# A change to a kernel

A Trainium2 kernel in raw Bass. Each change is traced through the code before it is run; then its result is given, and at the end why.

## The inputs

From the reference program:

~~~python
D_MODEL = 1024
BATCH = 1
SEQ = 256
DEPTH = 2
NSA_HEADS = 8
NSA_KV_GROUPS = 2
NSA_HPG = NSA_HEADS // NSA_KV_GROUPS
NSA_HEAD_DIM = 64
NSA_WIDTH = NSA_HEADS * NSA_HEAD_DIM
NSA_KV_WIDTH = NSA_KV_GROUPS * NSA_HEAD_DIM
NSA_N_KV = 6
CMP_BLOCK = 32
CMP_STRIDE = 16
SEL_BLOCK = 64
SEL_TOP_N = 16
WINDOW = 512
NSA_QBLOCK = 64
POOL_WINDOWS = (2, 4, 8, 16)
POOL_GROUPS = len(POOL_WINDOWS)
POOL_WIDTH = D_MODEL - NSA_WIDTH
POOL_GROUP_DIM = POOL_WIDTH // POOL_GROUPS
A_IN = NSA_WIDTH + NSA_N_KV * NSA_KV_WIDTH + 3 * NSA_HEADS + POOL_WIDTH
GLA_HEADS = 4
GLA_KEY_WIDTH = D_MODEL // 2
GLA_VAL_WIDTH = D_MODEL
GLA_DK = GLA_KEY_WIDTH // GLA_HEADS
GLA_DV = GLA_VAL_WIDTH // GLA_HEADS
GLA_GATE_RANK = 16
GLA_TAU = 16.0
GLA_CHUNK = 64
C_IN = 2 * GLA_KEY_WIDTH + 2 * GLA_VAL_WIDTH + GLA_GATE_RANK
D_FF = 4 * D_MODEL
N_EVEN = (DEPTH + 1) // 2
N_ODD = DEPTH // 2
ALPHA = (2 * DEPTH) ** 0.25
BETA = (8 * DEPTH) ** -0.25
LN_EPS = 1e-5
MASK_VALUE = -1e30
DEPTH_2 = 1
def setup_inputs(seed=0):
    out = dict(first_inputs(seed))
    for name, value in second_inputs(seed + 1).items():
        if name != "x":
            out[name + "_2"] = value
    return out
def setup_inputs(seed=0):
    import zlib
    import numpy as np
    out = dict(_drawn_inputs(seed))
    spreads = {}
    factors = {'a_cmp_pos': 8.0,
     'a_cmp_b1': 21.903,
     'c_gate_b': 5.487,
     'dn_norm_g_2': 2.846,
     'sgu_ln_g_2': 6.026,
     'sgu_ln_b_2': 37.303,
     'spatial_b_2': 2.9,
     'router_group_b_2': 6.204,
     'router_expert_b_2': 32.968,
     'ln2_b_2': 2.858}
    for name, (base, spread) in spreads.items():
        noise = np.random.default_rng([zlib.crc32(name.encode()), seed]).standard_normal(out[name].shape)
        drawn = base * np.exp(spread * noise) if base else spread * noise
        out[name] = __import__('jax').numpy.asarray(drawn.astype(out[name].dtype))
    for name, factor in factors.items():
        out[name] = (out[name] * factor).astype(out[name].dtype)
    return out
~~~

## The kernel

This version passes the check below. Parts that the changes do not touch are left out, as marked.

~~~python
from contextlib import ExitStack
import concourse.bass as bass
from concourse import mybir
ALU = mybir.AluOpType
ACT = mybir.ActivationFunctionType
AX = mybir.AxisListType
F32 = mybir.dt.float32
BF16 = mybir.dt.bfloat16
F32R = mybir.dt.float32r
P = 128
T = 256
TT = T // P
D = 1024
KT = D // P
# ... lines 15 to 29 left out
PER_GROUP = NEXP // GROUPS
SLOT_TILES = GROUPS + 1
VECTORS = 16 * 14
SMALL = 16 * 8
FIRST_SMALL = 16 * 3
LEVELS = 7
BASE = 4
SUB = 1 << BASE
SQ = 32
REP = 4
def build(nc, A, out):
    def bc(ap, shape):
        return ap.broadcast_to(shape)
    with ExitStack() as ctx:
        def sb(name, shape, dt=F32):
            return ctx.enter_context(nc.sbuf_tensor(name, shape, dt))
        sems = {}
        def S(name):
            if name not in sems:
                sems[name] = ctx.enter_context(nc.semaphore(name))
            return sems[name]
# ... lines 51 to 56 left out
        x_hi, x_lo = x_both[:, 0], x_both[:, 1]
# ... lines 58 to 61 left out
        ident = sb("ident", [P, P])
# ... lines 63 to 68 left out
        hmask = sb("hmask", [P, 4])
        vec = sb("vec", [P, P])
# ... lines 71 to 83 stand in the diff
        shifts = sb("shifts", [P, GROUPS, GROUPS])
        start_of = sb("start_of", [P, GROUPS], BF16)
# ... lines 86 to 90 left out
        adt = sb("adt", [P, 2, 8])
        st = sb("st", [P, 96])
# ... lines 93 to 100 stand in the diff
        ring_e = sb("ring_e", [P, PIECE + 64])
        with nc.sbuf_tensor("AR", [P, 15500], F32) as AR:
            pass
        expert = sb("expert", [P, 13584], F32R)
        def carve(off, *dims, p=P):
            n = 1
            for d in dims:
                n *= d
            v = AR[0:p, off:off + n]
            if len(dims) == 1:
                return v
# ... lines 112 to 118 stand in the diff
                        ("b3", 8), ("norm_g", 2),
                        ("dn_g", 1), ("sp_b", 8), ("cmp_b1", 2), ("router_g", 8), ("router_b", 8)):
# ... lines 121 to 127 left out
        a_g = carve(2048, TT, 24)
# ... lines 129 to 138 left out
        a_S = carve(5664, 3, BANK)
        a_T = carve(7200, 3, BANK)
        a_m = carve(8736, 64)
        a_ci = carve(8800, 16)
        a_gT = carve(8800, T)
        a_rc = carve(9056, 4, T)
        a_u = [carve(10080 + i * 1088, 4, 16 + T) for i in range(3)]
        a_r = a_rc
        poolw = carve(13344, 4, P)
# ... lines 148 to 161 left out
        c_k3, c_q3 = carve(12288, 4, P), carve(12800, 4, P)
# ... lines 163 to 170 stand in the diff
        s_WT = s_Bl
# ... lines 172 to 187 left out
        s_abT = carve(11276, T)
        xs_hi, xs_lo = (expert[:, o:o + KT * 3 * P].rearrange("p (k n) -> p k n", k=KT) for o in (0, 3072))
        e_y = [(x_hi[:].rearrange("p (t h) n -> p t h n", t=TT)[:, i].rearrange("p h n -> p (h n)"),
                x_lo[:].rearrange("p (t h) n -> p t h n", t=TT)[:, i].rearrange("p h n -> p (h n)")) for i in range(TT)]
# ... lines 192 to 198 stand in the diff
        e_lg = carve(14608, TT, 20)
# ... lines 200 to 208 left out
        def cols(pre, src, c0, n, first=0):
            for i in range(n):
                c = c0 + W * i
                chunks.append(((pre, first + i), [((0, P), src[:, c:c + W].rearrange("(k p) n -> p k n", p=P), (KT, W))]))
        def paired(pre, src, c0, n, first=0):
# ... lines 214 to 216 left out
        def rowsof(pre, src, r0, n, first=0):
# ... lines 218 to 296 left out
        before = []
# ... lines 298 to 303 left out
        for n, (name, parts) in enumerate(chunks):
# ... lines 305 to 319 left out
        def claim(pe, name, bank):
            n = used[bank]
            used[bank] += 1
            use[name] = bank, n
            if n:
                pe.wait_ge(S(f"evac{bank}"), n)
            return PS[:, bank, :]
        def close(ins, name, chunk=None):
            bank, n = use[name]
            ins.then_inc(S(f"full{bank}"), 1)
            pieces_for[name] = reached[0]
            filled_by[name] = len(filled)
            if chunk is not None:
                release[chunk] = f"full{bank}", n + 1
        def full(eng, name):
            bank, n = use[name]
            eng.wait_ge(S(f"full{bank}"), n + 1)
            return PS[:, bank, :]
        def evacuated(ins, name):
            ins.then_inc(S(f"evac{use[name][0]}"), 1)
# ... lines 340 to 348 left out
        def _(pe):
# ... lines 350 to 376 left out
            def products(out, a_hi, a_lo, b_hi, b_lo, first, last):
                mm(out, a_hi, b_hi, start=first, stop=False, skip_group_check=True)
                mm(out, a_hi, b_lo, start=False, stop=False, skip_group_check=True)
                return mm(out, a_lo, b_hi, start=False, stop=last, skip_group_check=True)
# ... lines 381 to 454 left out
            def with_norm(chunk, bank, l):
# ... lines 456 to 458 left out
                def high(m, b):
# ... lines 460 to 462 left out
                    else:
                        pe.wait_ge(S("x_hi"), l + 1)
# ... lines 465 to 486 left out
            def pair_with_norm(pre, i, l):
# ... lines 488 to 497 left out
                def rounded(t, b):
                    if (t, b) == (0, 1):
                        pe.wait_ge(S("x_hi"), l + 1)
# ... lines 501 to 627 left out
            def last_rows(chunks, k0, pre, ready, ln=None, then=None):
# ... lines 629 to 636 left out
                for half in range(2):
                    for i in range(2):
                        if (half, i) == (1, 1) and ln == 4:
                            routed_transposes(0)
                        elif (half, i) == (1, 1) and ln is not None:
# ... lines 642 to 646 left out
                if ln is not None and then is not None:
# ... lines 648 to 651 left out
            def turned(src, pre):
                ps = claim(pe, pre, nxt(4, 8))
                for m in range(2):
                    for t in range(TT):
# ... lines 656 to 672 stand in the diff
                    ps = claim(pe, (pre, j), 2 + j)
                    for k in (2 * j, 2 * j + 1):
                        for t in range(TT):
                            o = (k - 2 * j) * T + t * P
                            ins = nc.tensor.transpose(ps[:, o:o + P], src[:, t, k * P:(k + 1) * P], ident[:])
                    close(ins, (pre, j))
            def norm_transposes(l, t):
                for b in range(2):
                    pe.wait_ge(S("normed"), 2 * (TT * l + t) + b + 1)
                    for e in range(2):
                        ps = claim(pe, (f"nT{l}", t, b, e), 4 + 2 * b + e)
                        for i in range(2):
                            k = 4 * b + 2 * e + i
                            ins = nc.tensor.transpose(ps[:, i * P:(i + 1) * P], res[:, t, k * P:(k + 1) * P], ident[:])
                        close(ins, (f"nT{l}", t, b, e))
            def routed_transposes(t):
                for half in range(2):
                    read_out(pe, ("m4", t, half))
                for b in range(2):
                    ps = claim(pe, ("rT", t, b), 4 + 2 * t + b)
                    for i in range(4):
                        k = 4 * b + i
# ... lines 695 to 710 stand in the diff
                    pe.wait_ge(S("o_split"), TT + 2 + 4 + 4 + 1 + i)
# ... lines 712 to 847 left out
            pe.wait_ge(S("identity"), 1)
# ... lines 849 to 863 left out
            nc.tensor.transpose(ps[:, 0:P], rows, ident[:])
            ins = nc.tensor.transpose(ps[:, P:2 * P], rowc, ident[:])
# ... lines 866 to 876 left out
            close(ins, "ac1")
# ... lines 878 to 884 stand in the diff
            for g in range(2):
                mm(ps[g * 64:g * 64 + 64, 0:15], w2c[:, 0, :], a_g1[:, g * 15:g * 15 + 15], start=True, stop=True, skip_group_check=True)
            for g in range(2):
                ins = mm(ps[:, P + g * 64:P + g * 64 + 64], a_g1v[:, g].rearrange("p i c -> p (i c)"), w2c[:, 1, :], start=True, stop=True, skip_group_check=True)
# ... lines 889 to 897 stand in the diff
            read_out(pe, "ac2")
# ... lines 899 to 907 left out
            def scores(u):
# ... lines 909 to 912 left out
                mm(ps.rearrange("p (h k) -> p h k", h=nh)[:, :, t * P:nk], identb[:], maskb[:].unsqueeze(1).broadcast_to([P, nh, P]),
# ... lines 914 to 943 left out
            for g in range(2):
                for t in range(TT):
                    ins = nc.tensor.transpose(ps[:, (g * TT + t) * P:(g * TT + t + 1) * P], a_pc[:, t, 4 * g:4 * g + 4].rearrange("p h c -> p (h c)"), ident[:])
# ... lines 947 to 950 left out
            for t in range(TT):
                claim(pe, ("o", t), t)
                for g in range(2):
                    for i in range(4):
                        mm(PS[:, t, i * P:(i + 1) * P], a_vc2[:, i, 64 * g:64 * g + P], a_pcT[:, g, t, :],
                           start=(g + i == 0), stop=False, skip_group_check=True)
            for n, u in enumerate(units):
# ... lines 958 to 960 left out
                if n:
# ... lines 962 to 968 stand in the diff
                    ins = mm(ps[:, (g - 2 * j) * T:(g - 2 * j + 1) * T], poolw[:, g, :], a_r[:, g, :], start=True, stop=True)
# ... lines 970 to 991 left out
            advance(steps)
# ... lines 993 to 1003 stand in the diff
                close(ins, ("gz", t))
# ... lines 1005 to 1083 left out
            def head_transposes(what, hb, t, src):
                ps = claim(pe, (what, hb, t), nxt(0, 6))
                for h in range(4):
                    ins = nc.tensor.transpose(ps[:, h * P:(h + 1) * P], src[:, h, t * P:(t + 1) * P], ident[:])
                close(ins, (what, hb, t))
            def each_turned(name, src, t):
                ps = claim(pe, name, nxt(0, 6))
                for h in range(4):
                    ins = nc.tensor.transpose(ps[:, h * P:(h + 1) * P], src[:, t, h, :], ident[:])
                close(ins, name)
            for hb in range(2):
                if hb == 0:
                    turn[0] += 2
# ... lines 1097 to 1103 stand in the diff
                    advance(steps)
                    steps = pair("k", 0, (nxt(), nxt()))
# ... lines 1106 to 1268 left out
            pe.wait_ge(S("router_sums"), 1)
# ... lines 1270 to 1345 left out
        def _(ve):
            v = nc.vector
            steps = [0]
            def after(ins):
                steps[0] += 1
                ins.then_inc(S("vec_step"), 1)
                ve.wait_ge(S("vec_step"), steps[0])
# ... lines 1353 to 1368 left out
            def split_operand(src, k):
                h, lo = flat(o_hi[:, k:k + 2]), flat(o_lo[:, k:k + 2])
                after(v.tensor_copy(h, src))
                v.tensor_tensor(lo, src, h.bitcast(F32), ALU.subtract).then_inc(S("o_split"), 1)
# ... lines 1373 to 1385 left out
            def normalize(t):
                ve.wait_ge(S("deviation"), n_norm[0] * TT + t + 1)
                after(v.reciprocal(st[:, 16 * t + 15:16 * t + 16], st[:, 16 * t + 14:16 * t + 15]))
                for n in range(2):
                    r = res[:, t, n * BANK:(n + 1) * BANK]
                    v.tensor_scalar(r, r, st[:, 16 * t + 12:16 * t + 13], st[:, 16 * t + 15:16 * t + 16], ALU.subtract, ALU.mult).then_inc(S("normed"), 1)
            def low_half(l, t, b):
# ... lines 1393 to 1395 left out
                else:
                    ve.wait_ge(S("x_hi"), l + 1)
                ks, ts = slice(4 * b, 4 * b + 4), slice(t * P, (t + 1) * P)
                v.tensor_tensor(x_lo[:, ks, ts], n_v[:, ks, ts], x_hi[:, ks, ts].bitcast(F32), ALU.subtract).then_inc(S("x_split"), 1)
            def affine_half(l, t, b):
# ... lines 1401 to 1406 left out
                if (t, b) != (0, 1):
                    read_out(ve, (f"nT{l}", t, b, 1))
                    v.tensor_copy(x_hi[:, ks, ts], n_v[:, ks, ts]).then_inc(S("x_hi_vector"), 1)
            def last_norm(l, alpha):
# ... lines 1411 to 1413 left out
                def centred(t):
                    ve.wait_ge(S("variance"), n_norm[0] * TT + t + 1)
                    for n in range(2):
                        r = half(res, t, n)
                        v.scalar_tensor_tensor(r, r, st[:, 16 * t + 12:16 * t + 13], half(gb, 0, n), ALU.subtract, ALU.mult).then_inc(S("centred"), 1)
# ... lines 1419 to 1459 left out
            for g in range(2):
                v.memset(a_kk[64 * g:64 * g + 64, 1 - g], 0.0)
# ... lines 1462 to 1467 stand in the diff
            v.tensor_copy(w_hi[:, 0, halves[0]], ring[:, 0, halves[0]]).then_inc(S("first_hi"), 1)
            for h in range(2):
                for j in (2 * h, 2 * h + 1):
                    ve.wait_ge(S("x0_hi"), j + 1)
                    ps = full(ve, ("xT", j))
                    evacuated(v.tensor_tensor(flat(x_lo[:, 2 * j:2 * j + 2]), ps, flat(x_hi[:, 2 * j:2 * j + 2]).bitcast(F32), ALU.subtract), ("xT", j))
                ve.wait_ge(S("hi_split" if h else "first_hi"), 1)
                v.tensor_tensor(w_lo[:, 0, halves[h]], ring[:, 0, halves[h]], w_hi[:, 0, halves[h]].bitcast(F32), ALU.subtract)\
                    .then_inc(S("pieces_split" if h else "first_lo"), 1)
            pieces[0] = 1
# ... lines 1478 to 1483 stand in the diff
            ps = bank(("acmp", 0), 1).rearrange("p (v n e) -> p v n e", v=2, e=2)
# ... lines 1485 to 1490 left out
            for kv in range(2):
                for h in range(2):
                    ins = v.tensor_tensor(a_kb[:, kv, 8 * h:8 * h + 8], a_k2[:, kv, :, 8 * h:8 * h + 120].rearrange("q g (c p) -> q p g c", p=8),
                                          posc[:, kv, 8 * h:8 * h + 8].unsqueeze(2).unsqueeze(3).broadcast_to([P, 8, 2, NCMP]), ALU.add)
            ins.then_inc(S("cmp_blocks"), 1)
# ... lines 1496 to 1506 stand in the diff
                v.tensor_copy(a_kc[64 * g:64 * g + 64, g], ps[64 * g:64 * g + 64, 0:NCMP])
            v.memset(a_vc[:, :, 1, :], 0.0)
            ve.wait_ge(S("consts"), 1)
            for g in range(2):
                ins = v.tensor_tensor(a_vc[:, :, 2 * g, :], ps[:, P + 64 * g:P + 64 * g + 64].unsqueeze(1).broadcast_to([P, 4, 64]),
                                      hmask[:].unsqueeze(2).broadcast_to([P, 4, 64]), ALU.mult)
            evacuated(ins, "ac2")
            split_ahead(pieces_for["ag"], 2)
            sc = a_sc[:, :, :, 0:NCMP]
            cmx, csum = a_m[:, 0:16].rearrange("p (t h) -> p t h", t=TT), a_m[:, 16:32].rearrange("p (t h) -> p t h", t=TT)
            def over_c(ap):
                return ap.unsqueeze(3).broadcast_to([P, TT, 8, NCMP])
            ps = bank("asc", 1)[:, 0:256].rearrange("p (t h c) -> p t h c", t=TT, h=4)
            for g in range(2):
                ins = v.tensor_tensor(sc[:, :, 4 * g:4 * g + 4], ps[:, :, :, NCMP * g:NCMP * g + NCMP],
                                      cma[:, :, 0:NCMP].unsqueeze(2).broadcast_to([P, TT, 4, NCMP]), ALU.add)
            evacuated(ins, "asc")
            read("asc", 1)
            after(v.tensor_reduce(cmx, sc, AX.X, ALU.max))
            v.tensor_tensor(sc, sc, over_c(cmx), ALU.subtract).then_inc(S("c_shifted"), 1)
            ve.wait_ge(S("c_exp"), 1)
            after(v.tensor_tensor(sc, sc, cmk[:, :, 0:NCMP].unsqueeze(2).broadcast_to([P, TT, 8, NCMP]), ALU.mult))
            after(v.tensor_reduce(csum, sc, AX.X, ALU.add))
            after(v.tensor_scalar(csum, csum, 1e-30, None, ALU.max))
            after(v.reciprocal(csum, csum))
            read("agT", 1)
# ... lines 1533 to 1539 stand in the diff
                nh = 4 if t == 0 else 2
                m = a_m[:, 32 + 8 * (n % 4):32 + 8 * (n % 4) + nh]
# ... lines 1542 to 1544 left out
                v.tensor_reduce(m, ps, AX.X, ALU.max, negate=True).then_inc(S("maxima"), 1)
            def weigh(n):
# ... lines 1547 to 1554 left out
                v.tensor_tensor(s, s, w.unsqueeze(2).broadcast_to([P, nh, nk]), ALU.mult).then_inc(S("probs"), 1)
# ... lines 1556 to 1574 left out
            def feed_forward(l, ln):
                for c in range(NFF):
# ... lines 1577 to 1583 left out
                    else:
                        for m in range(2):
                            ps = bank(((f"f{l}w1", c), m))
                            ve.wait_ge(S("low_part"), 2 * (l * (NFF - 2) + c - 2) + m + 1)
                            ins = v.tensor_tensor(h[:, m * T:(m + 1) * T], ps[:, 0:T], h[:, m * T:(m + 1) * T], ALU.add)
# ... lines 1589 to 1593 left out
                    v.tensor_tensor(lo, h, hi.bitcast(F32), ALU.subtract).then_inc(S("hidden"), 1)
                layer_norm(ln + 1, ALPHA1)
            ve.wait_ge(S("small"), SMALL)
            def over_n(i):
# ... lines 1598 to 1612 stand in the diff
                evacuated(v.scalar_tensor_tensor(c_la[:, t, :], ps, 0.0, c_t1[:, t, :], ALU.min, ALU.subtract), ("gz", t))
# ... lines 1614 to 1616 left out
            for t in range(TT):
                read(("gb", t))
                ts = slice(t * P, (t + 1) * P)
# ... lines 1620 to 1623 left out
            def to_end(c):
                o = c % 2 * CH + CH - 1
                return c_eb[:, c // 2, :, o:o + 1].broadcast_to([P, 4, CH])
# ... lines 1627 to 1658 left out
            feed_forward(1, 2)
# ... lines 1660 to 1666 stand in the diff
            v.tensor_tensor(y_, s_ab[:, :, 0:8], adt[:, 1:2].broadcast_to([P, TT, 8]), ALU.add).then_inc(S("ab_ready"), 1)
# ... lines 1668 to 1670 left out
            v.tensor_scalar(beta, beta, 1.0, None, ALU.add)
            after(v.scalar_tensor_tensor(y_, y_, 0.0, f_kb, ALU.max, ALU.add))
            v.reciprocal(beta, beta)
            v.scalar_tensor_tensor(g_, y_, -1.0, adt[:, 0:1].broadcast_to([P, TT, 8]), ALU.mult, ALU.mult).then_inc(S("dn_gates"), 1)
# ... lines 1675 to 1677 left out
            for i in range(P // SQ):
                d = slice(SQ * i, SQ * (i + 1))
                ins = v.tensor_copy(unit[d], ident[d, d])
            after(ins)
            def gate_rows(hb):
                for t in range(TT):
                    v.tensor_tensor(s_M[:, 4 * t:4 * t + 4], trif[:].unsqueeze(1).broadcast_to([P, 4, P]),
                                    g_[:, t, 4 * hb:4 * hb + 4].unsqueeze(2).broadcast_to([P, 4, P]), ALU.mult).then_inc(S("gate_rows"), 1)
# ... lines 1686 to 1708 left out
            v.tensor_tensor(f_kd, glast, gcum, ALU.subtract).then_inc(S("gate_diff"), 1)
            for hb in range(2):
# ... lines 1711 to 1767 left out
                for j in range(SUB - 1):
# ... lines 1769 to 1771 left out
                    shape = [P, 2, SUB // REP, SUB - 1 - j]
# ... lines 1773 to 1844 left out
            for i in range(4):
# ... lines 1846 to 1850 left out
                v.tensor_tensor(y, y, sg, ALU.add).then_inc(S("y_rows"), 1)
                if i % 2:
                    for j in (i - 1, i):
                        ps = bank(("yT", j)).rearrange("p (k t) -> p k t", k=4)
                        ve.wait_ge(S("y_hi"), j + 1)
                        ks, ts = slice(4 * (j // 2), 4 * (j // 2) + 4), slice(j % 2 * P, (j % 2 + 1) * P)
                        evacuated(v.tensor_tensor(o_lo[:, ks, ts], ps, o_hi[:, ks, ts].bitcast(F32), ALU.subtract), ("yT", j))
                        read_out(ve, ("yT", j))
                        v.memset(cst[:, 2:3], 0.0).then_inc(S("o_split"), 1)
# ... lines 1860 to 1866 stand in the diff
                    b = slice(n * BANK, (n + 1) * BANK)
                    v.scalar_tensor_tensor(xt[:, t, b], res[:, t, b], st[:, 16 * t + 12:16 * t + 13], gb[:, 0, b], ALU.subtract, ALU.mult)\
                        .then_inc(S("r_centred"), 1)
            def scaled(t):
                ve.wait_ge(S("deviation"), n_norm[0] * TT + t + 1)
                after(v.reciprocal(st[:, 16 * t + 15:16 * t + 16], st[:, 16 * t + 14:16 * t + 15]))
                for n in range(2):
                    ve.wait_ge(S("r_centred"), 2 * t + n + 1)
                    x = xt[:, t, n * BANK:(n + 1) * BANK]
                    ins = v.scalar_tensor_tensor(x, x, st[:, 16 * t + 15:16 * t + 16], gb[:, 1, n * BANK:(n + 1) * BANK], ALU.mult, ALU.add)
                ins.then_inc(S("xt_ready"), 1)
            def low_rows(t):
                ve.wait_ge(S("r_hi"), t + 1)
                v.tensor_tensor(r_lo[t], xt[:, t], r_hi[t].bitcast(F32), ALU.subtract).then_inc(S("r_split"), 1)
# ... lines 1881 to 1883 left out
                evacuated(v.scalar_tensor_tensor(e_lg[:, t], ps, st[:, 16 * t + 15:16 * t + 16], w_c[:], ALU.mult, ALU.add), ("rl", t))
# ... lines 1885 to 1921 left out
            v.tensor_reduce(first[:], largest, AX.X, ALU.max).then_inc(S("first_known"), 1)
# ... lines 1923 to 1937 left out
            def low_half(h):
# ... lines 1939 to 1942 left out
                v.tensor_tensor(lo, r, w.bitcast(F32), ALU.subtract).then_inc(S("pieces_split" if h else "first_low"), 1)
# ... lines 1944 to 1954 left out
            v.tensor_tensor(sm(12, 1), sm(10, 1), sm(6, 1), ALU.subtract).then_inc(S("router_arg"), 1)
# ... lines 1956 to 1965 left out
            v.tensor_tensor(e_cl[:, :, 1], sm(8), e_cl[:, :, 0].bitcast(F32), ALU.subtract).then_inc(S("combined"), 1)
# ... lines 1967 to 2011 left out
        def _(act):
            a = nc.scalar.activation
            steps = [0]
            def after(ins):
                steps[0] += 1
                ins.then_inc(S("act_step"), 1)
                act.wait_ge(S("act_step"), steps[0])
            pieces = [0]
            def split_ahead(n, ahead=PARTS - 1):
                while pieces[0] < min(n + ahead, len(split)):
# ... lines 2022 to 2027 left out
                    a(w_hi[:, m % PARTS], ring_at(index[split[m]]), ACT.Copy).then_inc(S("hi_split"), 1)
# ... lines 2029 to 2049 left out
            def direct_half(l, t, b, ahead=0):
                affine_half(l, t, b, x_hi, ahead).then_inc(S("x_hi_direct"), 1)
            def plain_half(l, t, b):
                evacuated(affine_half(l, t, b, n_v), (f"nT{l}", t, b, 0))
            def layer_norm(l, last=False):
# ... lines 2055 to 2057 left out
                if not last:
# ... lines 2059 to 2062 left out
                    a(x_hi[:, 4:8, 0:P], n_v[:, 4:8, 0:P], ACT.Copy).then_inc(S("x_hi"), 1)
# ... lines 2064 to 2072 left out
            for h in range(2):
                for j in (2 * h, 2 * h + 1):
                    ps = full(act, ("xT", j))
                    a(flat(x_hi[:, 2 * j:2 * j + 2]), ps, ACT.Copy).then_inc(S("x0_hi"), 1)
            half = slice(PIECE // 2, PIECE)
            arrived(act, split[0])
            a(w_hi[:, 0, half], ring[:, 0, half], ACT.Copy).then_inc(S("hi_split"), 1)
            pieces[0] = 1
            def queries(j, ahead):
                ps = bank(("aq", j), ahead).rearrange("p (m t) -> p m t", m=2)
                for half in range(2):
                    ins = a(a_q[64 * j:64 * j + 64, half::2], ps[64 * half:64 * half + 64], ACT.Copy, scale=64.0 ** -0.5)
                evacuated(ins, ("aq", j))
            def pool_input(j):
                ps = bank(("au", j), 1)
# ... lines 2088 to 2095 stand in the diff
            ps = bank("ac1", 1)
            read_out(act, "vec")
            a(a_g1, ps[0:64, 0:30], ACT.Gelu_apprx_tanh, bias=col("cmp_b1", 0)[0:64])
            for g in range(2):
                ins = a(a_g1v[:, g, :, 0:NCMP], ps[64:P, 30 + g * NCMP:30 + (g + 1) * NCMP].unsqueeze(1).broadcast_to([64, 4, NCMP]),
                        ACT.Gelu_apprx_tanh, bias=col("cmp_b1", 1)[64:P])
# ... lines 2102 to 2116 stand in the diff
            for t in range(TT):
                ins = a(a_v[t][:, :, 0:3:2, :], ps[:, t * T:(t + 1) * T].rearrange("p (a g n) -> p a g n", a=2, g=2), ACT.Copy)
# ... lines 2119 to 2138 left out
            for t in range(TT):
                ps = bank(("o", t)).rearrange("p (i q) -> p i q", i=4)
                a(o_hi[:, 0:4, t * P:(t + 1) * P], ps, ACT.Copy).then_inc(S("attn_hi"), 1)
# ... lines 2142 to 2148 left out
            def feed_forward(l, ln):
# ... lines 2150 to 2154 left out
                for c in range(2, NFF):
                    for m in range(2):
# ... lines 2157 to 2159 left out
                        a(f_h[:, c % 4, m * T:(m + 1) * T], ps[:, T:], ACT.Copy).then_inc(S("low_part"), 1)
# ... lines 2161 to 2227 left out
            def squares(what, hb, n, src, sums):
                if n >= 2:
                    bank((what, hb, n - 2), 1)
                a(flat(s_sq[:, n % 2]), flat(src), ACT.Square).then_inc(S(sums), 1)
# ... lines 2232 to 2240 left out
            def delta_norm(hb):
# ... lines 2242 to 2246 left out
                for j in range(2):
                    k = 4 * hb + 2 * j
                    act.wait_ge(S("dn_gated"), 4 * hb + 2 + j + 1)
                    a(flat(o_hi[:, k:k + 2]), flat(s_on[:, 2 * j:2 * j + 2]), ACT.Copy).then_inc(S("dn_hi"), 1)
# ... lines 2251 to 2354 left out
            for i in range(4):
                read(("gd", i))
                g = flat(s_gd[:, 2 * i:2 * i + 2])
                a(g, g, ACT.Sigmoid).then_inc(S("gd_gate"), 1)
            split_ahead(pieces_for[("uv", 2)], PARTS)
            for i in range(4):
                read(("gs", i))
                g = flat(s_gs[:, 2 * i:2 * i + 2])
                a(g, g, ACT.Sigmoid).then_inc(S("gs_gate"), 1)
# ... lines 2364 to 2367 left out
            for j in range(4):
                ps = bank(("gT", j))
                a(flat(x_hi[:, 2 * j:2 * j + 2]), ps, ACT.Copy).then_inc(S("gated_hi"), 1)
            for j in range(4):
                ps = bank(("yT", j)).rearrange("p (k t) -> p k t", k=4)
                a(o_hi[:, 4 * (j // 2):4 * (j // 2) + 4, j % 2 * P:(j % 2 + 1) * P], ps, ACT.Copy).then_inc(S("y_hi"), 1)
            def turned_half(t, b):
                ps = full(act, ("rT", t, b)).rearrange("p (k n) -> p k n", k=KT // 2)
                evacuated(a(e_xT[:, KT // 2 * b:KT // 2 * (b + 1), t * P:(t + 1) * P], ps, ACT.Copy), ("rT", t, b))
            def rounded_r(t):
# ... lines 2378 to 2384 stand in the diff
            turned_half(0, 0)
# ... lines 2386 to 2388 left out
            full(act, ("m4", 1, 1))
# ... lines 2390 to 2395 left out
            def rounded_half(chunk, h):
                w, r = (x.rearrange("p (u k n) -> p u k n", u=2, n=W)[:, :, 2 * h:2 * h + 2]
                        for x in (w_hi[:, part[chunk] % PARTS], ring_at(index[chunk])))
                a(w, r, ACT.Copy).then_inc(S("hi_split" if h else "first_high"), 1)
# ... lines 2400 to 2422 left out
            def hidden_high(e):
                for s in tiles_of(e):
                    ps = bank(("hT", e, s))[:, 0:T].rearrange("p (k n) -> p k n", k=2)
                    c = slice(parity(e, s) * P, parity(e, s) * P + P)
                    a(e_hi[:, :, c], ps, ACT.Copy).then_inc(S("expert_hi"), 1)
            def rows_high(e):
                for s in tiles_of(e):
                    for half in range(2):
                        ps = bank(("y", s, half))
                        a(e_y[s][0][:, half * BANK:(half + 1) * BANK], ps, ACT.Copy).then_inc(S("expert_rows"), 1)
# ... lines 2433 to 2452 left out
            a(e_hi, ps, ACT.Copy).then_inc(S("expert_hi"), 1)
# ... lines 2454 to 2456 left out
        def _(pool):
            gp = nc.gpsimd
            steps = [0]
            def after(ins):
                steps[0] += 1
                ins.then_inc(S("pool_step"), 1)
                pool.wait_ge(S("pool_step"), steps[0])
# ... lines 2464 to 2466 left out
            def load_affine(n, rows=gb):
                for i in range(2):
                    gp.dma_start(rows[:, i, :], AFF[n][i].unsqueeze(0).broadcast_to([P, D])).then_inc(S("affine"), 16)
# ... lines 2470 to 2476 left out
            gp.tensor_copy(identb[:], ident[:]).then_inc(S("identity"), 1)
# ... lines 2478 to 2492 left out
            gp.tensor_scalar(cma[:], cmk[:], -1.0, -NEG, ALU.add, ALU.mult).then_inc(S("consts"), 1)
# ... lines 2494 to 2518 left out
            for g, src in enumerate((ub, uc, ub, uc)):
                ins = gp.tensor_tensor(a_r[:, g], src[:, g, 16:E], a_rc[:, g], ALU.mult)
            after(ins)
            gp.tensor_tensor(a_r, a_r, ua[:, :, 16:E], ALU.subtract).then_inc(S("pooled"), 1)
            def affine(n, l):
                for t in range(TT):
# ... lines 2525 to 2528 left out
                    after(gp.tensor_tensor(xt[:, t, :], res[:, t, :], gb[:, 0, :], ALU.mult))
                    gp.tensor_tensor(xt[:, t, :], xt[:, t, :], gb[:, 1, :], ALU.add).then_inc(S("xt_ready"), 1)
                if n + 1 < len(AFF) and l != 3:
                    pool.wait_ge(S("xt_ready"), (l + 1) * TT)
                    load_affine(n + 1)
# ... lines 2534 to 2541 stand in the diff
            affine(3, 3)
            def bmask(ap):
                return ap.unsqueeze(1).broadcast_to([P, 4, P])
            for hb in range(2):
                for t in range(TT):
                    pool.wait_ge(S("decay_exp"), hb * TT + t + 1)
                    gp.tensor_tensor(s_DT[:, t], s_D[:, t], bmask(trif[:]), ALU.mult).then_inc(S("decay_masked"), 1)
                pool.wait_ge(S("convolved"), 6 * (hb + 1))
                gp.memset(s_Ti, 0.0).then_inc(S("inverse_zero"), 1)
                for l in range(BASE, LEVELS):
                    for t in range(TT):
                        read_out(pool, ("at", hb, t))
                        if l > BASE:
                            full(pool, ("Yl", hb, l - 1, t))
                        gp.tensor_tensor(s_Bl[:, t], s_B[:, t], bmask(lvl[:, l - BASE]), ALU.mult).then_inc(S("level_mask"), 1)
            pool.wait_ge(S("o_split"), TT + 2 + 4 + 4)
            load_affine(4, res)
            gp.dma_start(u_w, A["spatial_w_2"][0].rearrange("g t s -> t g s")).then_inc(S("sp_w"), 16)
# ... lines 2560 to 2568 left out
        def _(sp):
            for t in range(TT):
                sp.dma_start(xt[:, t], A["x"][0, t * P:(t + 1) * P, :]).then_inc(S(f"x_in{t}"), 16)
            def load_vectors():
                sp.wait_ge(S("rows_zero"), 1)
                loads = []
                def load(dst, src):
                    loads.append(sp.dma_start(dst, src).then_inc(S("vectors"), 16))
# ... lines 2577 to 2589 left out
            def load_small():
                def load(dst, src, done="small"):
                    sp.dma_start(dst, src).then_inc(S(done), 16)
# ... lines 2593 to 2605 left out
            def load_expert(what, e, k0, kn, ring_part, first_group):
                group = (first_group + e // PER_GROUP) % GROUPS
                src = A[f"expert_w_{what}_2"][0][bass.ds(group * PER_GROUP + e % PER_GROUP, 1)]
# ... lines 2609 to 2617 left out
            small = load_small()
            for n, (name, parts) in enumerate(chunks):
                if n == RING:
                    load_vectors()
                if n >= RING:
# ... lines 2623 to 2625 left out
                    else:
                        sp.wait_ge(S(f"full{cmp_used[0]}"), cmp_used[1] + 1)
                if n == 0:
                    (_, src, _), = parts
                    for h, name in enumerate(("first_weights", "weights0")):
                        dst = ring[:, 0, h * PIECE // 2:(h + 1) * PIECE // 2].rearrange("p (k n) -> p k n", n=W)
                        sp.dma_start(dst, src[:, h * KT // 2:(h + 1) * KT // 2, :]).then_inc(S(name), 16)
# ... lines 2633 to 2640 left out
                for where, src, (k, c) in parts:
# ... lines 2642 to 2646 left out
                    sp.dma_start(dst, src).then_inc(S(f"weights{slots[n]}"), 16)
# ... lines 2648 to 2673 left out
~~~

## The check

Each version is built for the chip and then run in the instruction-level simulator with its race detector on. The run must end, and the outputs must be finite and agree with the reference within bounds. A version can fail by a data race, a semaphore race, a deadlock, NaN or inf, wrong values, a read of memory that it has not written, or a refusal by the build. The simulator fills memory that was never written with NaN and refuses most reads of bytes that still belong to an earlier tile. The race detector takes semaphore waits and drains, with what follows from them, as order. Queue order serves between TensorE's matmuls and transposes, except in the row-tile case below; on another engine it does not order a compute instruction's write after an earlier compute instruction's read, whatever the distance. It also counts as data races, when nothing orders them, two engines on one PSUM bank and 32-partition quadrant, reads included; two matmuls from different row tiles of one tiling mode into one bank and quadrant; and two Pool instructions in which different Q7 cores both read or both write the same 16 partitions, the cores being counted from each operand's start partition. A wait on an engine's compute instruction covers its earlier compute instructions. Most reads of SBUF or PSUM bytes last written under another tensor's name are refused, padding included.

## Change 1, to the kernel above

~~~diff
--- before.py
+++ after.py
@@ -71,13 +71,13 @@
         cw = sb("cw", [P, P])
         w2c = sb("w2c", [CH, 2, 64])
         posc = cw[:, 96:P].rearrange("p (v k) -> p v k", v=2)
-        NARROW = {"wga": (0, 24), "wsm": (192, 16), "wsm2": (320, 16)}
-        NARROW_PARTS = (slice(0, 320), slice(320, 448))
-        w_rt = sb("w_rt", [P, KT, 20])
+        NARROW = {"wga": (0, 24, 0), "wsm": (192, 16, 16), "wsm2": (320, 16, 16)}
+        w_rt_wide = sb("w_rt", [P, KT * 20 + 12])
+        w_rt = w_rt_wide[:, 0:KT * 20].rearrange("p (k n) -> p k n", k=KT)
         w_rc = sb("w_rc", [P, 2, 20])
         w_c = sb("w_c", [P, 20])
         def narrow_view(t, name):
-            o, n = NARROW[name]
+            o, n, _ = NARROW[name]
             return t[:, o:o + KT * n].rearrange("p (k n) -> p k n", n=n)
         slot_no = sb("slot_no", [P, SLOT_TILES * P])
         counts = sb("counts", [P, 2, GROUPS])
@@ -93,8 +93,9 @@
         cst = sb("cst", [P, 4])
         s_ab = sb("s_ab", [P, TT, 16])
         s_sc = sb("s_sc", [P, 8, TT, 8])
-        sb("spacer", [P, 56])
-        with nc.sbuf_tensor("n_hi", [P, 448], F32R) as n_hi, nc.sbuf_tensor("n_lo", [P, 448], F32R) as n_lo, \
+        stack = sb("stack", [P, 32])
+        sb("spacer", [P, 12])
+        with nc.sbuf_tensor("narrow", [P, 896], F32) as narrow, \
                 nc.sbuf_tensor("s_vn", [P, 4, P], F32) as s_vn, nc.sbuf_tensor("trif", [P, P], F32) as trif, \
                 nc.sbuf_tensor("lvl", [P, LEVELS - BASE, P], BF16) as lvl, nc.sbuf_tensor("unit", [P, SQ], F32) as unit:
             pass
@@ -112,7 +113,6 @@
             names = "abcd"[:len(dims)]
             kw = {names[i]: dims[i] for i in range(len(dims) - 1)}
             return v.rearrange(f"p ({' '.join(names)}) -> p {' '.join(names)}", **kw)
-        narrow = carve(7200, 448)
         wsm, wsm2, wga = (narrow_view(narrow, name) for name in ("wsm", "wsm2", "wga"))
         VEC = {}
         for name, n in (("pool_scale", 4), ("g0", 8), ("g2", 8), ("b0", 8), ("b2", 8), ("g1", 8), ("g3", 8), ("b1", 8),
@@ -163,8 +163,8 @@
         c_rs = carve(8192, 4, T)
         c_at = carve(10240, TT, 4, P)
         c_S = carve(11264, 4, T)
-        c_a = carve(14336, T, p=17)
-        gw2 = carve(14592, 512, p=17)
+        c_a = carve(14336, T)
+        gw2 = carve(14592, 512)
         s_q, s_k, s_v = carve(0, 4, T), carve(1024, 4, T), carve(2048, 4, T)
         s_o, s_on = s_q, s_k
         s_Bl, s_M = carve(1024, TT, 4, P), carve(2048, 8, P)
@@ -192,7 +192,7 @@
         e_y += [(expert[:, o:o + D], expert[:, o + D:o + 2 * D]) for o in (6144, 8192, 10240)]
         e_P = expert[:, 8192:9472].rearrange("p (t n) -> p t n", t=TT)
         e_xT = carve(10240, KT, T)
-        e_lT = carve(14864, P, p=20)
+        e_lT = carve(14864, P)
         e_PT = expert[:, 12288:13568].rearrange("p (s n) -> p s n", s=SLOT_TILES)
         e_cl = expert[:, 13568:13584].rearrange("p (t a e) -> p t a e", t=TT, a=2)
         e_sg, e_h = carve(13584, 2, T), carve(14096, 2, T)
@@ -656,17 +656,26 @@
                         ins = nc.tensor.transpose(ps[:, m * T + t * P:m * T + (t + 1) * P], src[:, t * T + m * P:t * T + (m + 1) * P], ident[:])
                 close(ins, pre)
             def with_x(ps, name):
-                pe.wait_ge(S("narrow_split"), 1 if name == "wga" else 2)
-                o, n = NARROW[name]
-                for k in range(KT):
-                    c = slice(o + k * n, o + k * n + ps.shape[0])
-                    ins = products(ps, n_hi[:, c], n_lo[:, c], x_hi[:, k, :], x_lo[:, k, :], k == 0, k == KT - 1)
+                if name == "wga":
+                    pe.wait_ge(S("first_small"), FIRST_SMALL)
+                else:
+                    pe.wait_ge(S("small"), SMALL)
+                o, n, back = NARROW[name]
+                for i in range(2):
+                    for x in (x_hi, x_lo):
+                        for q in range(4):
+                            k = 4 * i + q
+                            c = o + k * n - back
+                            ins = mm(ps[32 * q:32 * q + 32, 0:T], narrow[:, c:c + 32], x[:, k, :].bitcast(F32), start=i == 0 and x is x_hi,
+                                     stop=i == 1 and x is x_lo, skip_group_check=True)
                 return ins
+            def summed(ps, parts, t, o, n):
+                return mm(ps, parts[:, t * P:(t + 1) * P], stack[:, o:o + n], start=True, stop=True)
             def by_tokens(src, n, raw, pre, lo=0):
                 read_out(pe, raw)
                 ps = claim(pe, pre, nxt(lo, 8))
                 for t in range(TT):
-                    ins = nc.tensor.transpose(ps[:, t * 32:t * 32 + n], src[0:n, t * P:(t + 1) * P], ident[0:n, 0:n])
+                    ins = summed(ps[:, t * 32:t * 32 + n], src, t, 16, n)
                 close(ins, pre)
             def transposes(src, pre):
                 for j in range(4):
@@ -695,16 +704,18 @@
                         ins = nc.tensor.transpose(ps[:, i * P:(i + 1) * P], by_k(res[:, t])[:, k, :], ident[:])
                     close(ins, ("rT", t, b))
             def router_logits(t):
-                ps = claim(pe, ("lT", t), 0)[0:20, 0:P]
+                ps = claim(pe, ("lT", t), 0)
                 for b in range(2):
                     read_out(pe, ("rT", t, b))
-                    for k in range(4 * b, 4 * b + 4):
-                        ins = mm(ps, w_rt[:, k, :], e_xT[:, k, t * P:(t + 1) * P], start=k == 0, stop=k == KT - 1)
+                    for q in range(4):
+                        k = 4 * b + q
+                        ins = mm(ps[32 * q:32 * q + 32, 0:P], w_rt_wide[:, 20 * k:20 * k + 32], e_xT[:, k, t * P:(t + 1) * P],
+                                 start=b == 0, stop=b == 1, skip_group_check=True)
                 close(ins, ("lT", t))
             def logits_by_token(t):
                 read_out(pe, ("lT", t))
                 ps = claim(pe, ("rl", t), 1)
-                close(nc.tensor.transpose(ps[:, 0:20], e_lT, ident[0:20, 0:20]), ("rl", t))
+                close(summed(ps[:, 0:20], e_lT, 0, 0, 20), ("rl", t))
             def sums_to_router():
                 n = [None] * 4
                 for i in (1, 2, 3):
@@ -878,7 +889,7 @@
             cmp_used.extend(use["ac1"])
             advance(steps)
             ps = claim(pe, "ag", nxt())
-            ins = with_x(ps[:, 0:T], "wga")
+            ins = with_x(ps, "wga")
             close(ins, "ag")
             read_out(pe, "ac1")
             ps = claim(pe, "ac2", nxt())
@@ -889,9 +900,10 @@
             close(ins, "ac2")
             by_feature("ak")
             read_out(pe, "ag")
+            pe.wait_ge(S("stacked"), 1)
             ps = claim(pe, "agT", nxt())
             for t in range(TT):
-                ins = nc.tensor.transpose(ps[:, t * P:(t + 1) * P], a_gT[:, t * P:(t + 1) * P], ident[:])
+                ins = summed(ps[:, t * P:t * P + 24], a_gT, t, 0, 24)
             close(ins, "agT")
             for j in range(2):
                 read_out(pe, ("aq", j))
@@ -962,7 +974,7 @@
                     values(units[n - 1], n - 1)
             values(units[-1], len(units) - 1)
             pe.wait_ge(S("pooled"), 1)
-            pe.wait_ge(S("narrow_split"), 2)
+            pe.wait_ge(S("small"), SMALL)
             for j in range(2):
                 ps = claim(pe, ("ap", j), nxt(4, 8))
                 for g in (2 * j, 2 * j + 1):
@@ -993,11 +1005,11 @@
             turn[0] += 1
             by_feature(("gq", 0))
             ps = claim(pe, "ga", nxt())
-            ins = with_x(ps[0:16, 0:T], "wsm")
+            ins = with_x(ps, "wsm")
             close(ins, "ga")
             by_feature(("gq", 1))
             read_out(pe, "ga")
-            pe.wait_ge(S("gate_w"), 32)
+            pe.wait_ge(S("gate_w"), 80)
             for t in range(TT):
                 ps = claim(pe, ("gz", t), nxt())
                 ins = mm(ps, c_a[:, t * P:(t + 1) * P], gw2, start=True, stop=True)
@@ -1097,7 +1109,7 @@
                     steps = pair("q", 0, (0, 2))
                     advance(steps, 16)
                     ps = claim(pe, "abT", nxt())
-                    ins = with_x(ps[0:16, 0:T], "wsm2")
+                    ins = with_x(ps, "wsm2")
                     close(ins, "abT")
                     advance(steps, 4)
                     by_tokens(s_abT, 16, "abT", "ab")
@@ -1462,6 +1474,7 @@
                 v.memset(a_kc[64 * g:64 * g + 64, 1 - g], 0.0)
             for t in range(TT):
                 v.memset(a_v[t][:, :, 1, :], 0.0)
+            v.memset(w_rt_wide[:, KT * 20:], 0.0)
             v.memset(a_u[0][:, :, 0:16], 0.0).then_inc(S("vec_consts"), 1)
             halves = [slice(h * PIECE // 2, (h + 1) * PIECE // 2) for h in range(2)]
             ve.wait_ge(S("first_weights"), 16)
@@ -1478,6 +1491,8 @@
             for j in range(4):
                 read_out(ve, ("xT", j))
             v.memset(cst[:, 2:3], 0.0).then_inc(S("x_split"), 4)
+            ve.wait_ge(S("identity"), 1)
+            v.tensor_reduce(stack[:], ident[:].rearrange("p (q r) -> p r q", q=4), AX.X, ALU.add).then_inc(S("stacked"), 1)
             ps = bank("vec")
             v.tensor_copy(vec[:], ps[:, 0:P])
             evacuated(v.tensor_copy(cw[:], ps[:, P:2 * P]), "vec")
@@ -1496,11 +1511,6 @@
             split_ahead(pieces_for[("aq", 1)])
             ve.wait_ge(S("win_counts"), 1)
             v.reciprocal(a_rc[:, :, 0:16], a_rc[:, :, 0:16]).then_inc(S("win_recip"), 1)
-            def narrow_low(n):
-                c = NARROW_PARTS[n]
-                ve.wait_ge(S("narrow_hi"), n + 1)
-                v.tensor_tensor(n_lo[:, c], narrow[:, c], n_hi[:, c].bitcast(F32), ALU.subtract).then_inc(S("narrow_split"), 1)
-            narrow_low(0)
             split_ahead(pieces_for["ag"], 1)
             ps = bank("ac2", 1)
             for g in range(2):
@@ -1533,7 +1543,6 @@
             gates = a_g.rearrange("p t (h b) -> p t h b", b=3)
             after(v.tensor_tensor(csum, csum, gates[:, :, :, 0], ALU.mult))
             v.tensor_tensor(a_pc[:, :, :, 0:NCMP], sc, over_c(csum), ALU.mult).then_inc(S("cprobs"), 1)
-            narrow_low(1)
             units = [(t, g, a, h) for t in range(TT) for g in range(2) for a in range(2) for h in range(1 + t)]
             def maxima(n):
                 t, g, a, h = units[n]
@@ -1598,15 +1607,15 @@
                 r0, n = VEC["router_b" if i else "router_g"]
                 return vec[:, r0:r0 + n].unsqueeze(2).broadcast_to([P, KT, 20])
             b_part = s_vn[:].rearrange("p a b -> p (a b)")[:, 0:KT * 20].rearrange("p (k n) -> p k n", k=KT)
-            after(v.tensor_tensor(b_part, w_rt[:], over_n(1), ALU.mult))
+            after(v.tensor_tensor(b_part, w_rt, over_n(1), ALU.mult))
             v.tensor_reduce(w_rc[:, 0], b_part.rearrange("p k n -> p n k"), AX.X, ALU.add)
-            after(v.tensor_tensor(w_rt[:], w_rt[:], over_n(0), ALU.mult))
-            v.tensor_reduce(w_rc[:, 1], w_rt[:].rearrange("p k n -> p n k"), AX.X, ALU.add).then_inc(S("router_sums"), 1)
+            after(v.tensor_tensor(w_rt, w_rt, over_n(0), ALU.mult))
+            v.tensor_reduce(w_rc[:, 1], w_rt.rearrange("p k n -> p n k"), AX.X, ALU.add).then_inc(S("router_sums"), 1)
             feed_forward(0, 0)
             ve.wait_ge(S("x_split"), 12)
-            after(v.memset(c_a, 1.0))
             ps = bank("ga")
-            evacuated(v.tensor_copy(c_a[0:16, :], ps[0:16, 0:T]), "ga")
+            after(v.tensor_copy(c_a, ps[:, 0:T]))
+            evacuated(v.memset(c_a[0:1], 1.0), "ga")
             for t in range(TT):
                 ps = bank(("gz", t))
                 ve.wait_ge(S("softplus"), t + 1)
@@ -1660,7 +1669,7 @@
             beta, g_, gcum, glast, f_kd, e_g, f_kb, y_ = (s_sc[:, i] for i in range(8))
             v.memset(s_raw[:, :, :, 0:3], 0.0).then_inc(S("raw_pad"), 1)
             ps = bank("abT", 1)
-            evacuated(v.tensor_copy(s_abT[0:16], ps[0:16, 0:T]), "abT")
+            evacuated(v.tensor_copy(s_abT, ps[:, 0:T]), "abT")
             ps = bank("ab", 0)
             evacuated(v.tensor_copy(s_ab[:], ps[:, 0:64].rearrange("p (t c) -> p t c", t=TT)[:, :, 0:16]), "ab")
             read("ab", 0)
@@ -1860,7 +1869,7 @@
             ps = full(ve, "rc")[:, 0:40].rearrange("p (a n) -> p a n", a=2)
             after(v.tensor_tensor(w_c[:], ps[:, 0], brt[:], ALU.add))
             after(v.tensor_scalar(w_rc[:, 1], ps[:, 1], 1.0 / D, None, ALU.mult))
-            evacuated(v.tensor_tensor(w_rt[:], w_rt[:], w_rc[:, 1:2].broadcast_to([P, KT, 20]), ALU.subtract), "rc")
+            evacuated(v.tensor_tensor(w_rt, w_rt, w_rc[:, 1:2].broadcast_to([P, KT, 20]), ALU.subtract), "rc")
             def centred(t):
                 ve.wait_ge(S("variance"), n_norm[0] * TT + t + 1)
                 for n in range(2):
@@ -2088,8 +2097,6 @@
                 evacuated(a(a_u[0][:, 2 * j:2 * j + 2, 16:16 + T], ps.rearrange("p (a b) -> p a b", a=2), ACT.Copy), ("au", j))
             queries(0, 2)
             split_ahead(pieces_for[("acmp", 0)])
-            act.wait_ge(S("first_small"), FIRST_SMALL)
-            a(n_hi[:, NARROW_PARTS[0]], narrow[:, NARROW_PARTS[0]], ACT.Copy).then_inc(S("narrow_hi"), 1)
             queries(1, 2)
             act.wait_ge(S("vec_consts"), 1)
             pool_input(0)
@@ -2102,15 +2109,14 @@
             evacuated(ins, "ac1")
             pool_input(1)
             ps = bank("ag")
-            evacuated(a(a_gT, ps[:, 0:T], ACT.Sigmoid), "ag")
+            evacuated(a(a_gT, ps[:, 0:T], ACT.Copy), "ag")
             ps = bank("ak", 1).rearrange("p (a t) -> p a t", a=2)
             for g in range(2):
                 ins = a(a_kk[64 * g:64 * g + 64, g], ps[64 * g:64 * g + 64], ACT.Copy)
             evacuated(ins, "ak")
             ps = bank("agT", 1)
-            evacuated(a(a_g, ps[:, 0:TT * P].rearrange("p (t n) -> p t n", t=TT)[:, :, 0:24], ACT.Copy), "agT")
+            evacuated(a(a_g, ps[:, 0:TT * P].rearrange("p (t n) -> p t n", t=TT)[:, :, 0:24], ACT.Sigmoid), "agT")
             act.wait_ge(S("small"), SMALL)
-            a(n_hi[:, NARROW_PARTS[1]], narrow[:, NARROW_PARTS[1]], ACT.Copy).then_inc(S("narrow_hi"), 1)
             act.wait_ge(S("c_shifted"), 1)
             a(a_sc[:, :, :, 0:NCMP], a_sc[:, :, :, 0:NCMP], ACT.Exp).then_inc(S("c_exp"), 1)
             ps = bank("av", 1)
@@ -2378,7 +2384,7 @@
                 act.wait_ge(S("xt_ready"), 4 * TT + t + 1)
                 a(r_hi[t], xt[:, t], ACT.Copy).then_inc(S("r_hi"), 1)
             def logits_out(t):
-                evacuated(a(e_lT, full(act, ("lT", t))[0:20, 0:P], ACT.Copy), ("lT", t))
+                evacuated(a(e_lT, full(act, ("lT", t))[:, 0:P], ACT.Copy), ("lT", t))
             split_ahead(pieces_for[("m4", 0, 0)], 0)
             a(cst[:, 3:4], cst[:, 0:1], ACT.Sqrt)
             deviation(0)
@@ -2534,8 +2540,11 @@
             pool.wait_ge(S("hidden"), 2)
             affine(0, 0)
             pool.wait_ge(S("x_split"), 12)
-            gp.dma_start(gw2[0:16, :], A["c_gate_w2"][0]).then_inc(S("gate_w"), 16)
-            gp.dma_start(gw2[16:17, :], A["c_gate_b"]).then_inc(S("gate_w"), 16)
+            gp.memset(gw2, 0.0).then_inc(S("gate_zero"), 1)
+            pool.wait_ge(S("gate_zero"), 1)
+            for q in range(4):
+                gp.dma_start(gw2[32 * q + 16:32 * q + 32, :], A["c_gate_w2"][0]).then_inc(S("gate_w"), 16)
+            gp.dma_start(gw2[0:1, :], A["c_gate_b"]).then_inc(S("gate_w"), 16)
             affine(1, 1)
             pool.wait_ge(S("hidden"), NFF + 2)
             affine(2, 2)
~~~

### Trace

1. The diff, hunk by hunk.
- `NARROW` gains a third field (`back`). `w_rt` becomes a view of `w_rt_wide` [P,172].
- `stack` [P,32] is new, and `spacer` goes 56→12. `n_hi`/`n_lo` (448 F32R each) become `narrow` [P,896] F32; the AR carve at 7200 goes.
- `c_a`, `gw2` and `e_lT` grow from 17, 17 and 20 partitions to 128.
- `with_x` becomes four 32-column groups in fp32. `summed` replaces transposes in `by_tokens`, `agT` and `rl`. `router_logits` is split over quadrants.
- PE waits: `narrow_split` becomes `first_small` or `small`; `stacked` is new; `gate_w` goes 32→80.
- Vector: pad memset of `w_rt_wide`, reduce into `stack`, `narrow_low` removed, `c_a` and `s_abT` copied whole.
- Scalar: `narrow_hi` copies removed, Sigmoid moves from `a_gT` to `a_g`, `logits_out` copies 128 rows.
- Pool: `gw2` memset, then five DMAs.

2. Space. Added: `w_rt` 12 words and `stack` 32. Removed: `spacer` 56−12 = 44 words. The net is 0, and 896 = 2·448, so `s_vn`, `trif`, `lvl` and `unit` keep their offsets up to padding. Closed.

3. Lifetime of `narrow`. It is freed by `pass`, so `ring_e` overlays it as it overlaid `n_hi`. Does an early read find bytes of `ring_e`? The last reader is `with_x(ps, "wsm2")`, the same PE point that last read `n_hi`/`n_lo`, and columns stop at 448, inside the old `n_hi`. The writers are the small loads through the views `wga`, `wsm`, `wsm2`, now under the name `narrow`. `trif`, in the same overlay, is used by Pool later still (`bmask(trif[:])`). The load lines themselves are left out.

4. Columns read by `with_x`.
- wga: c = 24k; k=0 reads 0..32, k=4 reads 96..128, k=7 reads 168..200. The last reaches 8 columns into wsm.
- wsm: c = 176+16k, so k=0 reads 176..208 and k=7 reads 288..320. The real 16 columns are the upper half of each 32.
- wsm2: c = 304+16k, ending at 448.

Is 192..200 written when only `first_small` ≥ 48 has been waited? The old scalar code waited exactly that and then read `narrow[:, 0:320]` in a passing kernel, so columns 0..320 belong to those three loads. The other two wait `small` ≥ 128, which the old code waited before reading 320..448. All finite.

5. PSUM flags in `with_x`. For i=0, x_hi: q=0..3 write partitions 0, 32, 64 and 96 onward with start=True. Then x_lo accumulates, then i=1 (k=4..7) x_hi, x_lo, stop on the last. Could the start for q=1 clear the bits of q=0? The Trainium skill's PSUM page gives the zero region as the bank times the quadrants written, and M=32 at a 32-aligned start is one quadrant. Each quadrant has one start, its first write. That page also notes that float32r forces col_grp 0xf; both operands here are F32 (`narrow`, `x[...].bitcast(F32)`), so this does not arise. K is 128 for all, one row tile, so the row-tile race does not apply. `x is x_hi` compares the same Python objects. Column starts 0/32/64/96 are the tile positions the TensorE page names. Legal and right.

6. `stack`. `ident` viewed as (q r) → r q, reduced over q, gives stack[p,r] = 1 where p mod 32 = r. `identity` is waited first; its increment sits on a Pool copy that reads `ident`, after its making. PE waits `stacked` before `agT`; the later users `ab` and `rl` follow it on PE. Cycle? Vector reaches the reduce right after the `xT` work, needing only `identity`, which PE also needs for its first transposes. No cycle.

7. `agT`. `summed(ps[:, t*P:t*P+24], a_gT, t, 0, 24)` adds partitions 32q+r for r<24: full sums over k=q and q+4. Rows 24..31 go unselected. t=1's start clears t=0's bits, not its data, and nothing accumulates afterwards. Sigmoid now comes after summing, as a sum of partials requires; `a_g` receives columns 0:24, exactly those written. `a_gT` is copied from `ps[:, 0:T]`, all four quadrants written.

8. Removed waits. Vector lost `narrow_hi`, PE lost `narrow_split`.
- PE at `ag` followed by `w2c`: the old chain led to `first_small`, now waited directly.
- PE at `ap`: `poolw` was covered through `small`, now waited directly; `a_r` has `pooled`.
- Scalar keeps `act.wait_ge(S("small"), SMALL)`. Vector keeps `ve.wait_ge(S("small"), SMALL)` before `w_rt`.
- Vector's `gates` read follows `read("agT", 1)`, the evacuation that now carries the Sigmoid.
- PE's read of vector memsets such as the zeroed `a_g1v` tail is covered if PE waited the later vector `x_split`, as its earlier low products require; that line is left out.

No uncovered access is seen.

9. `c_a` and `gw2`. Columns 14336..14592 and 14592..15104 lie inside 15500 and beyond `expert` (13584). Does the wider partition range hit another tenant? `carve` always starts at partition 0, so any carved tenant of those columns already met rows 0..16. Vector copies [128,256], `after` waits, then `c_a[0:1]` becomes 1.0 and the evacuation rides on that memset, so the WAW is ordered and PE's `read_out(pe, "ga")` covers both. Pool memsets `gw2`, waits `gate_zero`, then loads rows 16–31, 48–63, 80–95, 112–127 and row 0: 5·16 = 80, the PE wait. Partial sums sit at 32q+16..32q+31, matching the weights; other rows are finite times zero; row 0 supplies the bias. The DMAs write disjoint rows. Correct.

10. `abT`. `s_abT` already had 128 partitions; all are now written from four written quadrants. `by_tokens` uses `stack[:, 16:32]`, matching back=16, and writes 16 columns at 0 and 32, the layout `s_ab` reads. Closed.

11. Router. `w_rt_wide[:, 20*k:20*k+32]`: k=7 reads 140..172, of which 160..172 is memset by vector at the start under the same name. Is the pad ordered for PE? It precedes `vec_consts`, and the final `w_rt` subtraction, which PE must already follow, is a later vector instruction; a wait on it covers the memset. Rows 20..31 hold the next block, finite. Starts at b=0, one per quadrant; b=1 adds k=4+q. `e_lT` is copied whole and `stack[:, 0:20]` folds it. The views of `w_rt` keep shape [P,8,20], so the vector operations are unchanged. Columns 14864..14992 were held by the smaller `e_lT`; `gw2`, now wider there, was last read by PE long before.

12. Neighbours. Pool's memset precedes DMAs on the same rows, closed by `gate_zero`. The vector reduce into `stack` writes fresh bytes. Two semaphores are added and two vanish. fp32 products with x_hi+x_lo are no less accurate than the three-product split.

13. Weighing. No fault follows from the printed lines. The riskiest new access is `with_x` over the 32-wide slices crossing block ends into four quadrants of one bank; it closes on `start=i == 0 and x is x_hi` with 32-row outputs, and on the `first_small`/`small` waits. What remains is unseen tenants of the widened buffers and unseen loads. The forecast is a pass.

Verdict before the run: it passes the check (chance of passing: 86 in 100).

### Result

The version failed with a data race.

~~~text
RaceCondition: Single-core race (core 0)
WRITE(AR) without proper synchronization with prior op READ(AR) which is Pool instruction #33, but this WRITE is only synchronized with Pool instructions through #9.
Prior Instruction I-11093 :  PL TensorCopy out=[dt.float32@AR_set+9056:[[15500, 128], [1, 16]]] in=[dt.int32@AR_set+8800:[[15500, 128], [1, 16]]]  update:S[pool_step]++1
Current Instruction I-9526 : ACT Activation wait:S[full0]>=2 out=[dt.float32@AR_set+8800:[[15500, 128], [1, 256]]] in=[dt.float32@PS_set:[[4096, 128], [1, 256]], 0, 1, 0] func=ActivationFunctionType.Copy  update:S[evac0]++1
~~~

## Trying a fix

Scalar's copy into `a_gT` (AR+8800, 256 words, after `full0` reaches 2) is not ordered after Pool instruction #33, the TensorCopy that reads `a_ci` (the same 8800, 16 int32 words) into `a_rc` at 9056. Scalar is ordered only after Pool's #9. Before the change, Vector waited `win_counts`, signalled `win_recip`, then ran `narrow_low(0)`; its `narrow_split` let PE start `ag`, whose full signal released Scalar. The change makes `with_x` wait `first_small` instead and removes `narrow_low(0)`, so that chain is cut. The repair here orders the overwrite after Pool's window copies. `win_recip` on Scalar restores the old link; a wait on PE would also serve, but only the write to `a_gT` conflicts. `narrow_split` 2 shows no like loss: `small`, `pooled` and the `a_pc` transposes cover its printed uses.

~~~diff
--- before.py
+++ after.py
@@ -2110,4 +2110,5 @@
             pool_input(1)
             ps = bank("ag")
+            act.wait_ge(S("win_recip"), 1)
             evacuated(a(a_gT, ps[:, 0:T], ACT.Copy), "ag")
             ps = bank("ak", 1).rearrange("p (a t) -> p a t", a=2)
~~~

The Vector reciprocal follows `win_counts`, which likely sits at or after Pool's last window copy, so the wait orders the write to `a_gT` after #33. It adds no cycle: Scalar already depended on that reciprocal through `narrow_split`, at the same place after `ag` is full. No space or count changes. Later Scalar work regains its old order too. The remaining risk is a second fault in the widened matmuls, `stack` or the overlays. Chance of passing: 80 in 100.

The patched version passed the check.

The run confirms that a Scalar wait on `win_recip` closes the reported race and that no second fault was hidden behind it; the patched version was not run on a chip. The patch cures the fault. It also orders the copy after Vector's reciprocal, which touches only `a_rc`; a wait on `win_counts` itself would be narrower. The forecast's "likely" rests on the left-out Pool lines. The copy can no longer overlap the count work, and the change's matmuls stay.

## Why change 1 failed

Two engines that touch the same bytes, one of them writing, need a chain of waits between them, whatever the names of the tensors. In the first passing kernel that chain ran through Vector's `ve.wait_ge(S("win_counts"), 1)`, the reciprocal and `narrow_split`. The increment of `win_counts` is left out, but the reciprocal reads and rewrites the columns that the Pool copy fills, and that kernel passed the race detector, so Vector's wait must cover the copy.

The printed signals from Vector that Scalar still waited for before this write, such as `vec_consts` and the evacuation of "vec", precede the `win_counts` wait, and PE waits `stacked` only after it has filled "ag".

A chip would be exposed too: the Trainium skill's overview says engines run independently, and unsynchronised access to the same memory is a real hazard. An early gate write would give Pool false counts (not run).

The trace in hindsight. Step 8 went wrong. It listed the waits lost with `narrow_hi` and `narrow_split` and closed on "No uncovered access is seen", asking after the small loads, `poolw`, `a_r`, the gates and Vector's memsets, but never after Pool's count work. It did not ask what Vector itself had waited for before it incremented `narrow_split`. The context lines directly above the deleted block show that wait.

Step 7 traced the contents of `a_gT` but never its address. The carves `a_ci` and `a_gT`, both at 8800, are printed, and neither stands in the diff.

Step 13 ranked the reads of `with_x` as the riskiest access, whereas the exposed one was an unmoved write whose ordering had been removed. The patched version leaves those reads as they were and passes. The column counts in steps 4, 9 and 11 recount correctly.

To carry over. When a change deletes a semaphore hop between engines, list every earlier wait that the deleted increment passed on, and check each downstream read or write, in a shared carve against the other tenants of the same columns too, for a conflicting access that only those waits ordered.
